# A change to a kernel

A Trainium2 kernel in raw Bass. Each change is traced through the code before it is run; then its result is given, and at the end why.

## The inputs

From the reference program:

~~~python
D_MODEL = 1024
BATCH = 1
SEQ = 512
DEPTH = 1
MEM_LEN = 256
EPS = 1e-6
POOL_WINDOWS = (2, 4, 8, 16)
POOL_GROUPS = len(POOL_WINDOWS)
POOL_GROUP_DIM = D_MODEL // 8
POOL_WIDTH = POOL_GROUPS * POOL_GROUP_DIM
MAX_WINDOW = max(POOL_WINDOWS)
SWA_HEAD_DIM = 64
SWA_HEADS = D_MODEL // SWA_HEAD_DIM
SWA_KV_HEADS = 2
SWA_GROUP = SWA_HEADS // SWA_KV_HEADS
SWA_WIDTH = SWA_HEADS * SWA_HEAD_DIM
SWA_KV_WIDTH = SWA_KV_HEADS * SWA_HEAD_DIM
WINDOW = 128
BLOCK = 128
ROPE_THETA = 10000.0
MEM_HEADS = 4
MEM_HEAD_DIM = D_MODEL // 8
MEM_WIDTH = MEM_HEADS * MEM_HEAD_DIM
N_BRANCHES = 3
IN_WIDTH = POOL_WIDTH + SWA_WIDTH + 2 * SWA_KV_WIDTH + MEM_WIDTH + N_BRANCHES * D_MODEL
PEER_HEADS = 8
N_KEYS = 128
N_EXPERTS = N_KEYS * N_KEYS
PEER_KEY_DIM = 256
PEER_HALF = PEER_KEY_DIM // 2
PEER_TOPK = 16
PEER_CHUNK = 128
NEG_INF = -1e30
kernel_name = "hybrid_pool_swa_mem_peer_block"
_drawn_inputs = setup_inputs
def setup_inputs(seed: int = 0) -> dict:
    key = jax.random.key(seed)
    ks = jax.random.split(key, 24)
    L, D = DEPTH, D_MODEL
    nrm = jax.random.normal
    x = nrm(ks[0], (BATCH, SEQ, D), jnp.float32)
    mem = nrm(ks[1], (BATCH, MEM_LEN, D), jnp.float32)
    positions = (jnp.arange(SEQ, dtype=jnp.int32)[None, :]
                 + jax.random.randint(ks[2], (BATCH, 1), 0, 1024, dtype=jnp.int32))
    return {
        "x": x,
        "mem": mem,
        "positions": positions,
        "norm1_g": 1.0 + 0.05 * nrm(ks[3], (L, D), jnp.float32),
        "mem_norm_g": 1.0 + 0.05 * nrm(ks[4], (L, D), jnp.float32),
        "w_in": nrm(ks[5], (L, D, IN_WIDTH), jnp.float32) * D ** -0.5,
        "w_pool": nrm(ks[6], (L, POOL_GROUPS, POOL_GROUP_DIM, POOL_GROUP_DIM), jnp.float32) * POOL_GROUP_DIM ** -0.5,
        "pool_scale": 1.0 + 0.1 * nrm(ks[7], (L, POOL_WIDTH), jnp.float32),
        "attn_sinks": 0.5 * nrm(ks[8], (L, SWA_HEADS), jnp.float32),
        "w_mem_kv": nrm(ks[9], (L, D, 2 * MEM_WIDTH), jnp.float32) * D ** -0.5,
        "w_branch_pool": nrm(ks[10], (L, POOL_WIDTH, D), jnp.float32) * POOL_WIDTH ** -0.5,
        "w_branch_swa": nrm(ks[11], (L, SWA_WIDTH, D), jnp.float32) * SWA_WIDTH ** -0.5,
        "w_branch_mem": nrm(ks[12], (L, MEM_WIDTH, D), jnp.float32) * MEM_WIDTH ** -0.5,
        "w_out": nrm(ks[13], (L, D, D), jnp.float32) * D ** -0.5,
        "norm2_g": 1.0 + 0.05 * nrm(ks[14], (L, D), jnp.float32),
        "peer_w_q": nrm(ks[15], (L, D, PEER_HEADS * PEER_KEY_DIM), jnp.float32) * D ** -0.5,
        "peer_sub_keys": nrm(ks[16], (L, PEER_HEADS, 2, N_KEYS, PEER_HALF), jnp.float32) * PEER_HALF ** -0.5,
        "peer_u": nrm(ks[17], (L, N_EXPERTS, D), jnp.float32) * D ** -0.5,
        "peer_v": nrm(ks[18], (L, N_EXPERTS, D), jnp.float32) * 0.5,
        "final_norm_g": 1.0 + 0.05 * nrm(ks[19], (D,), jnp.float32),
    }
def setup_inputs(seed=0):
    import zlib
    import numpy as np
    out = dict(_drawn_inputs(seed))
    spreads = {}
    factors = {'mem_norm_g': 3.722, 'attn_sinks': 8.0}
    for name, (base, spread) in spreads.items():
        noise = np.random.default_rng([zlib.crc32(name.encode()), seed]).standard_normal(out[name].shape)
        drawn = base * np.exp(spread * noise) if base else spread * noise
        out[name] = __import__('jax').numpy.asarray(drawn.astype(out[name].dtype))
    for name, factor in factors.items():
        out[name] = (out[name] * factor).astype(out[name].dtype)
    return out
~~~

## The kernel

This version passes the check below. Parts that the changes do not touch are left out, as marked.

~~~python
import math
from contextlib import ExitStack
import concourse.bass as bass
import numpy as np
from concourse import mybir
T, D, P = 512, 1024, 128
TT, KC = T // P, D // P
M = 256
MT = M // P
TD = T - P
DENSE = slice(P, T)
HEAD, WINDOW = 64, 128
POOL_WINDOWS = (2, 4, 8, 16)
PAD = max(POOL_WINDOWS)
PEER_H, TOPK, NKEYS = 8, 16, 128
HK = PEER_H * TOPK
NEXP = NKEYS * NKEYS
NI = NEXP // P
NEG = -1e30
BELOW = -3.0e38
EPS = 1e-6
S_KM, S_VM, S_K, S_V, S_POOL = 0, 4, 8, 9, 10
S_Q, S_QM, S_GATE = 14, 22, 26
GATE_CHUNKS = 5
S_OUT = S_GATE + GATE_CHUNKS * KC
S_PQ = S_OUT + KC
S_U = S_PQ + 2 * PEER_H
S_EV = S_U + NI
CHUNKS = S_EV + NI
# ... lines 30 to 36 stand in the diff
STAGE_T = 48
BLOCKS = TD // STAGE_T
PER = STAGE_T // TOK_I
GROUP = 8
SMALLS = 6
# ... lines 42 to 61 stand in the diff
    f32, f32r, f16, u32, i32 = (mybir.dt.float32, mybir.dt.float32r, mybir.dt.float16,
                                mybir.dt.uint32, mybir.dt.int32)
    ACT, ALU, AX = mybir.ActivationFunctionType, mybir.AluOpType, mybir.AxisListType
    with ExitStack() as ctx:
        arena_size = 212800
        arena = ctx.enter_context(nc.sbuf_tensor("arena", [P, arena_size], mybir.dt.uint8))
        arena_at = int(nc.sbuf_base) - arena_size
        assert arena_at % 32 == 0
        class Place:
            def __init__(self, at):
                self.at = at
            def __call__(self, name, shape, dt=f32):
                size = int(np.prod(shape)) * (2 if dt == f16 else 4)
                line = 512 if size % 512 == 0 else 64
                at = (arena_at + self.at + line - 1) // line * line
                t = nc.alloc_sbuf_tensor_at(name, [P] + list(shape), dt, offset=at)
                self.at = at - arena_at + size
                assert self.at <= arena_size, (name, self.at)
                return t
        keep = Place(0)
        x_sb = keep("x_sb", [TT, D])
        hT_hi = keep("hT_hi", [KC, T], f32r)
        hT_lo = keep("hT_lo", [KC, T], f32r)
        raw = keep("raw", [RAW, D])
        w_hi = keep("w_hi", [2, D], f32r)
        w_lo = keep("w_lo", [2, D], f32r)
        subkeys = keep("subkeys", [2 * PEER_H, NKEYS])
        abuf = Place(keep.at - 4 * 2 * PEER_H * NKEYS)("abuf", [4, TD])
        ident = keep("ident", [P])
        gains = keep("gains", [3, KC])
        pscale = keep("pscale", [4])
# ... lines 93 to 99 stand in the diff
        rstd = keep("rstd", [8])
        mx = keep("mx", [8])
        mcap = keep("mcap", [8])
        negm = keep("negm", [8])
        sdiff = keep("sdiff", [8])
        sexp = keep("sexp", [8])
        rsum = keep("rsum", [8])
        den = keep("den", [8])
        rinv = keep("rinv", [8])
        front = keep.at
        y = Place(front)
        yT_hi = y("yT_hi", [16, T], f32r)
        yT_lo = y("yT_lo", [16, T], f32r)
        s = Place(front)
# ... lines 114 to 118 left out
        assert s.at <= y.at
        a = Place(y.at)
# ... lines 121 to 139 left out
        p = Place(max(a.at, g.at))
# ... lines 141 to 145 left out
        prob1 = Place(max(a.at, g.at))("prob1", [TT, 2, 2 * WINDOW])
        assert TT * 2 * 2 * WINDOW * 4 <= p.at - max(a.at, g.at)
        prob = (prob0, prob1)
        r = Place(front)
        assert 4 * 4 * TD <= 4 * 2 * PEER_H * NKEYS
        IF = r("IF", [TT, HK])
        JF = r("JF", [TT, HK])
        FV = r("FV", [TT, HK])
        asel = r("asel", [HK])
        wsel = r("wsel", [HK])
        idx = r("idx", [2, HK], u32)
        x2n = Place(r.at)("x2n", [TT, D])
        gain2 = Place(r.at + 4 * TT * D)("gain2", [D])
# ... lines 159 to 179 stand in the diff
        G2 = o("G2", [GATE_PARTS, TD, 2], f16)
        eqI = o("eqI", [2, TOK_I, NKEYS], f16)
        ohJ = o("ohJ", [2, TOK_I, NKEYS], f16)
        ohI = o("ohI", [2, GATE_PARTS, TOK_I, NKEYS], f16)
        gstage = o("gstage", [2, NKEYS, STAGE_T])
        v = Place(late)
        a_in = v("a_in", [8, TD])
        g_in = v("g_in", [2, BLOCKS, GROUP, STAGE_T])
        wf = v("wf", [2, TD])
        wT_hi = v("wT_hi", [2, TD], f32r)
        wT_lo = v("wT_lo", [2, TD], f32r)
# ... lines 191 to 193 left out
        bank = [both01[:, 0:512], both01[:, 512:1024]]
# ... lines 195 to 199 left out
        raw_loaded = [sem(f"raw_loaded{i}") for i in range(RAW)]
# ... lines 201 to 224 left out
        sub_done, sub_read = sem("sub_done"), sem("sub_read")
# ... lines 226 to 234 left out
        gathered = [sem(f"gathered{i}") for i in range(SLOTS)]
# ... lines 236 to 249 left out
        def _(sp):
# ... lines 251 to 253 left out
            def load(n, slot, fresh=False):
                if not fresh:
                    sp.wait_ge(lo_ready, n - RAW + 1)
                sp.dma_start(raw[:, slot, :], stream[bass.ds(n, 1), :, :].rearrange("n p c -> p (n c)")
                             ).then_inc(raw_loaded[slot], 16)
            sp.dma_start(mem_sb[:, 0, :], dram["mem"][0:P, :]).then_inc(mem_loaded, 16)
            for n in range(2):
                load(n, n, fresh=True)
            for t in range(TT):
                sp.dma_start(x_sb[:, t, :], dram["x"][t * P:(t + 1) * P, :]).then_inc(x_loaded[t], 16)
            for n in range(2, RAW):
                load(n, n, fresh=True)
            smalls = [(pscale[:, :], dram["pscale"]),
                      (wpool[:, :, :], dram["wpool"]), (sinks[:, :], dram["sinks"].broadcast_to([P, 16])),
                      (freq[:, :], dram["freq"]), (pos_i[:, :], dram["positions"].broadcast_to([P, T])),
                      (subkeys[:, :, :], dram["subkeys"])]
            assert len(smalls) == SMALLS
# ... lines 271 to 283 stand in the diff
                             abuf[:, 2 * (dj % 2):2 * (dj % 2) + 2, :].rearrange("p n c -> p (n c)")
                             ).then_inc(a_stored[dj % 2], 16)
            def store_g(block, half, piece):
                q = NI // GROUP // 4
                rows = slice(piece * q * GROUP, (piece + 1) * q * GROUP)
                sp.dma_start(g_rows[piece * q:(piece + 1) * q, :, bass.ds(block, 1), :].rearrange(
                                 "g j b c -> j g (b c)"),
                             gstage[:, half, rows, :].rearrange("j (g i) t -> j g (i t)", i=GROUP)
                             ).then_inc(g_stored[half], 16)
            with sp.Fori(0, I_PLAIN // 2 - 2 + 1, 2) as j0:
                for k in range(RAW):
                    load(j0 * 2 + (first_u + k), (first_u + k) % RAW)
                    if k % 2:
                        store_a(j0, k // 2)
            def gate_block(b0, half, first=False):
                for k in range(PER):
                    at = I_PLAIN + half * PER + k
                    load(b0 * PER + (first_u + at), (first_u + at) % RAW)
                    if k % 2:
                        store_a(b0 * (PER // 2), at // 2)
                    if not first:
                        if k == 0:
                            sp.wait_ge(gate_read, b0 * (2 * PER) + (half * 2 * PER + 2))
# ... lines 307 to 313 left out
            def reload_a(j0, dj, fresh=False):
                slot = dj % 4
                if not fresh:
                    sp.wait_ge(weighted, j0 * 2 + (2 * dj - 6))
                sp.dma_start(a_in[:, 2 * slot:2 * slot + 2, :].rearrange("p n c -> p (n c)"),
                             a_rows[bass.ds(j0 + dj, 1), :, :].rearrange("n p c -> p (n c)")
                             ).then_inc(a_loaded[slot], 16)
            def reload_g(group, slot, done=None):
                if done is not None:
                    sp.wait_ge(weighted, done)
                sp.dma_start(g_in[:, slot, :, :, :].rearrange("j b i t -> j (b i t)"),
                             g_rows[bass.ds(group, 1), :, :, :].rearrange("g j b c -> j (g b c)")
                             ).then_inc(g_loaded[slot], 16)
            for k in range(I_TAIL):
                at = I_PLAIN + I_GATES + k
                load(first_u + at, (first_u + at) % RAW)
                if k % 2:
                    store_a(0, at // 2)
                if k == 0:
# ... lines 333 to 339 stand in the diff
                    for j in range(4):
                        if j < 2:
                            sp.wait_ge(a_stored[j], 32)
                        reload_a(0, j, fresh=True)
            for parity in range(2):
                sp.wait_ge(a_stored[parity], 16 * NI // 4)
            sp.dma_start(gfin[:, :], dram["gfin"].broadcast_to([P, D])).then_inc(gfin_loaded, 16)
            nxt = first_u + NI
            left = CHUNKS - nxt
            def value_step(j0, k, more=True, again=True):
                if more:
                    load(j0 * 2 + (nxt + k), (nxt + k) % RAW)
# ... lines 352 to 359 left out
            with sp.Fori(1, NI // 16 - 1) as b0:
# ... lines 361 to 364 left out
            for k in range(16):
# ... lines 366 to 368 left out
                value_step((NI - 16) // 2, k, more=i < left, again=i // 2 + 4 < NI // 2)
            for t in range(TT):
                sp.wait_ge(final_ready, t + 1)
                sp.dma_start(out[t * P:(t + 1) * P, :], x_sb[:, t, :]).then_inc(out_stored, 16)
            sp.wait_ge(out_stored, 16 * TT)
        @block.gpsimd
        def _(pool):
            step = Steps(pool, pool_step)
            step(pool.memset(ident[:, :], 0.0))
            pool.affine_select(out=ident[:, :], in_=ident[:, :], compare_op=ALU.not_equal, fill=1.0,
                               base=0, pattern=[[-1, P]], channel_multiplier=1).then_inc(consts, 1)
            step(pool.memset(mask[:, :, :], 0.0))
            for f in range(2):
                step(pool.affine_select(out=mask[:, f, :], in_=mask[:, f, :], compare_op=ALU.is_ge, fill=NEG,
                                        base=WINDOW, pattern=[[-1, 2 * WINDOW]], channel_multiplier=1))
                step(pool.affine_select(out=mask[:, f, :], in_=mask[:, f, :], compare_op=ALU.is_ge, fill=NEG,
                                        base=-1, pattern=[[1, 2 * WINDOW]], channel_multiplier=-1))
            step(pool.affine_select(out=mask[:, 0, :], in_=mask[:, 0, :], compare_op=ALU.is_ge, fill=NEG,
# ... lines 387 to 393 stand in the diff
            def low(n, k, pieces=1):
                pool.wait_ge(hi_ready, n + 1)
                for at in range(0, D, D // pieces):
                    cols = slice(at, at + D // pieces)
                    last = pool.tensor_tensor(w_lo[:, k % 2, cols], raw[:, k % RAW, cols],
                                              w_hi[:, k % 2, cols].bitcast(f32), ALU.subtract)
                last.then_inc(lo_ready, 1)
            with pool.Fori(0, QUARTERED - RAW + 1, RAW) as n0:
                for k in range(RAW):
                    low(n0 + k, k, pieces=4)
            with pool.Fori(QUARTERED, S_U // RAW * RAW - RAW + 1, RAW) as n0:
                for k in range(RAW):
                    low(n0 + k, k)
            for n in range(S_U // RAW * RAW, S_U):
                low(n, n)
            table = dram["stream"].rearrange("n p c -> (n p) c")
            def gather(g):
                if g == 0:
                    pool.wait_ge(ids_ready, 1)
                if g >= SLOTS:
                    pool.wait_ge(dotted, g - SLOTS + 1)
                pool.indirect_dma_start(rows[:, g % SLOTS, :], None, table,
                                        bass.IndirectOffsetOnAxis(idx[:, g // HK, g % HK:g % HK + 1], 0)
                                        ).then_inc(gathered[g % SLOTS], 16)
# ... lines 418 to 424 left out
        def _(pe):
# ... lines 426 to 459 left out
            def turn(src, tok_ready, base, k, first=False):
                if k >= 4 or not first:
                    pe.wait_ge(turned_lo, base + max(k - 3, 0))
# ... lines 463 to 468 left out
            def split_ready(base):
                return lambda k: pe.wait_ge(turned_lo, base + k + 1)
# ... lines 471 to 594 left out
            with pe.Fori(0, KC - 2 + 1, 2) as c0:
                for dc in range(2):
                    for b in range(3):
                        n = S_GATE + GATE_CHUNKS * dc + b
                        chunk(c0 * GATE_CHUNKS + n)
                        if b == 0:
                            pe.wait_ge(gated, c0 * 3 + (3 * dc + 3))
# ... lines 602 to 605 left out
                    pe.wait_ge(branch_read, c0 * 3 + (3 * dc + 3))
# ... lines 607 to 640 left out
            def queries(c0, dc, before=None):
                rn = R_PQ + dc
                chunk(c0 + (S_PQ + dc))
                pe.wait_ge(proj_read, c0 + (rn - 1))
                product(bank[rn % 2][:, :], (S_PQ + dc) % 2, hT, before=before)
            def sub_scores(c0, dc):
                b = dc % 2
                pe.wait_ge(proj_read, c0 + (R_PQ + dc + 1))
                pe.wait_ge(sub_read, c0 + (dc + 1))
# ... lines 650 to 652 left out
                last.then_inc(sub_done, 1)
# ... lines 654 to 668 left out
            pe.wait_ge(sub_read, 2 * PEER_H + 2)
# ... lines 670 to 677 left out
            with pe.Fori(0, I_GATES - 2 + 1, 2) as i0:
                for di in range(2):
                    experts(i0 + I_PLAIN, di)
                    for b in range(2):
# ... lines 682 to 684 left out
                        for tk in range(TOK_I // 2):
                            at = b * (TOK_I // 2) + tk
# ... lines 687 to 693 left out
            pe.wait_ge(gate_read, 2 * I_GATES + 2)
# ... lines 695 to 731 left out
        def _(act):
# ... lines 733 to 735 left out
            def split(base, loop=0):
                slot = base % RAW
                act.wait_ge(raw_loaded[slot], loop * (16 // RAW) + (base // RAW + 1) * 16)
                if base >= 2:
                    act.wait_ge(chunk_used, loop + (base - 1))
                act.activation(w_hi[:, base % 2, :], raw[:, slot, :], ACT.Copy).then_inc(hi_ready, 1)
# ... lines 742 to 760 left out
            def turn_high(gain, base, k):
                act.wait_ge(turned, base + k + 1)
# ... lines 763 to 880 left out
            with act.Fori(0, KC - 4 + 1, 4) as c0:
                for dc in range(4):
                    for q in range(GATE_CHUNKS):
                        base = S_GATE + GATE_CHUNKS * dc + q
                        split(base + 2, loop=c0 * GATE_CHUNKS)
                        if q == 0:
                            act.wait_ge(branch_read, c0 * 3 + (3 * dc + 3))
                        if q < 3:
                            act.wait_ge(chunk_used, c0 * GATE_CHUNKS + (base + 1))
                            act.activation(sg[:, q, :], bank[q][:, :], ACT.Sigmoid).then_inc(gated, 1)
                    act.wait_ge(merged, c0 + (dc + 1))
                    act.activation(mg_hi[:, bass.ds(c0 + dc, 1), :], part[:, 0:1, :], ACT.Copy).then_inc(merged_hi, 1)
            for k in range(KC - 1):
                split(S_OUT + k + 2)
# ... lines 895 to 897 left out
            split(S_OUT + KC - 1 + 2)
            for k in range(KC):
                turn_high(2, 2 * KC, k)
            with act.Fori(0, 2 * PEER_H - 4 + 1, 4) as c0:
                for dc in range(4):
                    base = S_PQ + dc
                    act.wait_ge(chunk_used, base + 1 + c0)
                    split(base + 2, loop=c0)
                    act.activation(qs[:, dc % 2, :], bank[(R_PQ + dc) % 2][:, :], ACT.Copy).then_inc(proj_read, 1)
            def gelu(i0, di):
                base = S_U + di
                split(base + 2, loop=i0)
                act.wait_ge(chunk_used, base + 1 + i0)
                if not (isinstance(i0, int) and i0 + di < 4):
                    if di % 2 == 0:
                        act.wait_ge(a_stored[di % 4 // 2], (i0 + di // 4 * 4) * 4)
                act.activation(abuf[:, di % 4, :], bank[6 + (R_U + di) % 2][:, 0:TD],
# ... lines 915 to 927 stand in the diff
                    if not first:
                        act.wait_ge(g_stored[half], b0 * (4 * 16))
                    for k in range(PER):
                        di = half * PER + k
                        gelu(b0 * (2 * PER) + I_PLAIN, di)
                        for b in range(2):
                            act.wait_ge(gate_mm, b0 * (4 * PER) + (2 * di + b + 1))
                            t0 = k * TOK_I + b * TOK_I // 2
                            act.activation(gstage[:, half, :, t0:t0 + TOK_I // 2].rearrange("p i t -> p t i"),
                                           bank[2 + b][:, :].rearrange("p (t i) -> p t i", i=NKEYS),
                                           ACT.Copy, scale=1.0 / GATE_SCALE).then_inc(gate_read, 1)
            gates_out(0, first=True)
            with act.Fori(1, BLOCKS // 2) as b0:
# ... lines 941 to 944 left out
            with act.Fori(I_PLAIN + I_GATES, NI - 7, 4) as i0:
                for di in range(4):
                    gelu(i0, di)
# ... lines 948 to 957 left out
            act.wait_ge(dotted, HK)
# ... lines 959 to 971 left out
        def _(dve):
# ... lines 973 to 977 left out
            def normalise(dst, src, t, col):
                dve.tensor_scalar(dst[:, t, :], src[:, t, :], rstd[:, col:col + 1], None, ALU.mult).then_inc(normed, 1)
# ... lines 980 to 984 left out
            for k in range(KC):
                dve.wait_ge(turned_hi, k + 1)
                dve.scalar_tensor_tensor(out=memT_lo[:, k, :], in0=bank[k][:, 0:M],
                                         scalar=gains[:, 1, k:k + 1], in1=memT_hi[:, k, :].bitcast(f32),
                                         op0=ALU.mult, op1=ALU.subtract).then_inc(turned_lo, 1)
# ... lines 990 to 1003 left out
            for made, (dst, quarter) in enumerate(((sinT, 0.0), (cosT, 0.25))):
# ... lines 1005 to 1011 left out
                dve.tensor_scalar(dst[:, :], turns, -limit, None, ALU.max).then_inc(angles, 1)
# ... lines 1013 to 1018 left out
            def turn_low(gain, base):
                for k in range(KC):
                    dve.wait_ge(turned_hi, base + k + 1)
                    dve.scalar_tensor_tensor(out=hT_lo[:, k, :], in0=bank[4 + k % 4][:, :],
                                             scalar=gains[:, gain, k:k + 1], in1=hT_hi[:, k, :].bitcast(f32),
                                             op0=ALU.mult, op1=ALU.subtract).then_inc(turned_lo, 1)
            turn_low(0, KC)
            dve.wait_ge(sines, 2)
            def rotate_bank(j, rn, dst):
                dve.wait_ge(swapped, j + 1)
                dve.tensor_tensor(dst, bank[rn % 2 if j < 3 else 0][:, :], cosT[:, :], ALU.mult).then_inc(proj_read, 1)
            def rotate(j, rn, dst, bank_done=False):
# ... lines 1031 to 1033 left out
                dve.tensor_tensor(dst, dst, swp[:, :], ALU.add).then_inc(rotated, 1)
            rotate(0, R_K, k_rot[:, :])
            def window(gi):
# ... lines 1037 to 1046 left out
                src, dst = sA, sB
                for lv in range(gi + 1):
                    sh = 1 << lv
                    step(dve.tensor_tensor(dst[:, PAD:], src[:, PAD:], src[:, PAD - sh:PAD + T - sh], ALU.add))
                    src, dst = dst, src
# ... lines 1052 to 1055 left out
                dve.tensor_tensor(ub[:, PAD:2 * PAD], dst[:, PAD:2 * PAD], ub[:, PAD:2 * PAD],
                                  ALU.add).then_inc(pooled, 1)
            def mix_low(gi):
                dve.wait_ge(y_hi, gi + 1)
                dve.scalar_tensor_tensor(out=yT_lo[:, gi, :], in0=bank[6 + gi % 2][:, :],
                                         scalar=pscale[:, gi:gi + 1], in1=yT_hi[:, gi, :].bitcast(f32),
                                         op0=ALU.mult, op1=ALU.subtract).then_inc(y_lo, 1)
# ... lines 1063 to 1068 left out
            def outputs_low(row, made):
                dve.wait_ge(y_hi, made)
                dve.tensor_tensor(yT_lo[:, row, :], bank[1][:, :], yT_hi[:, row, :].bitcast(f32),
                                  ALU.subtract).then_inc(y_lo, 1)
            for u in range(8):
# ... lines 1074 to 1077 left out
                for b in range(4):
# ... lines 1079 to 1081 left out
                    dve.tensor_tensor(pr[:, 2 * j:2 * j + 2, h, :],
                                      bank[2 + 2 * h + j][:, :].rearrange("p (n k) -> p n k", n=2), seen,
                                      ALU.add).then_inc(score_read, 1)
# ... lines 1085 to 1097 left out
                dve.tensor_tensor(pair[2], snk, pair[1], ALU.subtract).then_inc(capped, 1)
# ... lines 1099 to 1111 left out
            for u in range(4):
# ... lines 1113 to 1117 left out
                dve.tensor_scalar(negm[:, 0:TT], mx[:, 0:TT], -(P ** -0.5), None, ALU.mult).then_inc(capped, 1)
# ... lines 1119 to 1123 left out
                for n in range(TT):
                    dve.tensor_scalar(prob[u % 2][:, n, 0, :], prob[u % 2][:, n, 0, :], rinv[:, n:n + 1], None,
                                      ALU.mult).then_inc(prob_ready, 1)
# ... lines 1127 to 1131 left out
            with dve.Fori(0, KC) as c:
# ... lines 1133 to 1135 left out
                for q, b in enumerate((3, 5, 4)):
                    dve.tensor_tensor(part[:, q, :], sg[:, q, :], bank[b][:, :], ALU.mult).then_inc(branch_read, 1)
                dve.wait_ge(branch_read, c * 3 + 6)
                step(dve.tensor_tensor(part[:, 1, :], part[:, 1, :], part[:, 2, :], ALU.add))
                dve.tensor_tensor(part[:, 0, :], part[:, 0, :], part[:, 1, :], ALU.add).then_inc(merged, 1)
                dve.wait_ge(merged_hi, c + 1)
                dve.tensor_tensor(mg_lo[:, bass.ds(c, 1), :], part[:, 0:1, :],
                                  mg_hi[:, bass.ds(c, 1), :].bitcast(f32), ALU.subtract).then_inc(merged_lo, 1)
                dve.wait_ge(merged_lo, c + 1)
                assert step.made == per_turn
            step.value = first_step + per_turn * KC
            for t in range(TT):
# ... lines 1148 to 1151 left out
                for half in range(2):
                    cols = slice(half * 512, (half + 1) * 512)
                    last = dve.tensor_tensor(x_sb[:, t, cols], x_sb[:, t, cols], bank[2 * t + half][:, :], ALU.add)
                last.then_inc(x2_ready, 1)
            for t in range(TT):
                dve.wait_ge(std_ready, 1 + TT + t + 1)
                step(dve.reciprocal(rstd[:, t:t + 1], std[:, t:t + 1]))
# ... lines 1159 to 1247 stand in the diff
            step(dve.reciprocal(gsm[:, :], gsm[:, :]))
            dve.tensor_tensor(rows3, rows3, gsm[:, :].unsqueeze(2).broadcast_to([P, TT * PEER_H, TOPK]),
                              ALU.mult).then_inc(retrieved, 1)
            dve.wait_ge(spread, 3)
            def pairs(src):
                return src.unsqueeze(2).broadcast_to([P, TD, 2])
            dve.tensor_copy(I2[:, :, :], pairs(bank[2][:, 0:TD]))
            dve.tensor_copy(J2[:, :, :], pairs(bank[3][:, 0:TD]))
# ... lines 1256 to 1263 stand in the diff
            def one_hots(i0, di, first=False):
                toks = bass.ds(i0 * TOK_I + di * TOK_I, TOK_I)
                def over_keys(src):
                    return src.unsqueeze(2).broadcast_to(keys)
                dve.tensor_tensor(eqI[:, di % 2, :, :].rearrange(wide, e=2), ramp, over_keys(I2[:, toks, :]), ALU.is_equal)
                if not first:
                    dve.wait_ge(gate_mm, i0 * 2 + (2 * di - 2))
                dve.tensor_tensor(ohJ[:, di % 2, :, :].rearrange(wide, e=2), ramp, over_keys(J2[:, toks, :]), ALU.is_equal)
                dve.drain()
                for q in range(GATE_PARTS):
                    last = dve.tensor_tensor(ohI[:, di % 2, q, :, :].rearrange(wide, e=2),
                                             eqI[:, di % 2, :, :].rearrange(wide, e=2),
                                             over_keys(G2[:, q, toks, :]), ALU.mult)
                last.then_inc(hot_ready, 1)
            for di in range(SLOTS):
                one_hots(0, di, first=(di < 2))
                expert_dot(0, GATE_DOTS0 + di)
            with dve.Fori(SLOTS, I_GATES - SLOTS + 1, SLOTS) as i0:
# ... lines 1282 to 1289 stand in the diff
                if di % GROUP == 0:
                    dve.wait_ge(g_loaded[di // GROUP], i0 + 16)
                if not first:
                    dve.wait_ge(chunk_used, i0 + (S_EV + di - 1))
                tiles = "p (b t) -> p b t"
                dve.tensor_tensor(wf[:, di % 2, :].rearrange(tiles, b=BLOCKS),
                                  a_in[:, di % 8, :].rearrange(tiles, b=BLOCKS),
                                  g_in[:, di // GROUP, :, di % GROUP, :], ALU.mult).then_inc(weighted, 1)
                dve.wait_ge(weighted_hi, i0 + (di + 1))
                dve.tensor_tensor(wT_lo[:, di % 2, :], wf[:, di % 2, :], wT_hi[:, di % 2, :].bitcast(f32),
                                  ALU.subtract).then_inc(weighted_lo, 1)
            def value_dot(k):
                g = HK + k
                slot = g % SLOTS
                dve.wait_ge(gathered[slot], (g // SLOTS + 1) * 16)
                dve.wait_ge(dotted, g)
                if k == 0:
                    last = dve.tensor_scalar(both01[:, :], rows[:, slot, :], wsel[:, 0:1], None, ALU.mult)
                else:
# ... lines 1309 to 1325 stand in the diff
            dve.wait_ge(dotted, 2 * HK)
            dve.tensor_tensor(x_sb[:, 0, :], x_sb[:, 0, :], both01[:, :], ALU.add).then_inc(x3_ready, 1)
            for t in range(1, TT):
                if t < TT - 1:
                    dve.wait_ge(summed, TT - 1 + t)
                else:
                    dve.wait_ge(chunk_used, CHUNKS)
                for half in range(2):
                    cols = slice(half * 512, (half + 1) * 512)
                    last = dve.tensor_tensor(x_sb[:, t, cols], x_sb[:, t, cols], bank[2 * t + half][:, :], ALU.add)
                last.then_inc(x3_ready, 1)
            for t in range(TT):
                dve.wait_ge(final_std, t + 1)
                step(dve.reciprocal(rstd[:, t:t + 1], std[:, t:t + 1]))
                dve.scalar_tensor_tensor(out=x_sb[:, t, :], in0=x_sb[:, t, :], scalar=rstd[:, t:t + 1],
                                         in1=gfin[:, :], op0=ALU.mult, op1=ALU.mult).then_inc(final_ready, 1)
def layout(inputs):
# ... lines 1343 to 1354 left out
    vals = w_kv[:, 4 * P:].reshape(KC, P, T)
# ... lines 1356 to 1406 left out
~~~

## The check

Each version is built for the chip and then run in the instruction-level simulator with its race detector on. The run must end, and the outputs must be finite and agree with the reference within bounds. A version can fail by a data race, a semaphore race, a deadlock, NaN or inf, wrong values, a read of memory that it has not written, or a refusal by the build. The simulator fills memory that was never written with NaN and refuses most reads of bytes that still belong to an earlier tile.

## Change 1, to the kernel above

~~~diff
--- before.py
+++ after.py
@@ -30,7 +30,7 @@
 RAW = 4
 Q_ORDER = [q // 2 + 4 * (q % 2) for q in range(8)]
 R_KM, R_K, R_V, R_POOL, R_Q, R_QM, R_PQ, R_U = 0, 4, 5, 6, 10, 18, 22, 38
-I_PLAIN, I_GATES = 64, 48
+I_PLAIN, I_GATES = 60, 48
 I_SPREAD = 2
 I_TAIL = NI - I_PLAIN - I_GATES
 TOK_I = TD // I_GATES
@@ -42,20 +42,21 @@
 QUARTERED = 28
 AHEAD = 6
 SLOTS = 8
-TOP_DOTS, TAIL_DOTS = 12, 12
-GATE_DOTS0 = (TT - 1) * TOP_DOTS
-LATE_DOTS0 = GATE_DOTS0 + I_GATES + TAIL_DOTS
-GELU_I = 28
-GATHER_C = 14
+GATE_DOTS0 = 48
+TAIL_DOTS0 = GATE_DOTS0 + I_GATES
+EARLY = TT - 1
+DOT_LEAD, DOT_EVERY = 16, 2.6
+GELU_I = 4
+GATHER_C = 10
 def late_dots(i):
-    if i < GELU_I - 2:
-        return min(HK, LATE_DOTS0 + (i + 1) * 4 // 3)
-    return min(2 * HK, HK + max(0, i - GELU_I + 1) * 4 // 3)
+    return min(2 * HK, HK + max(0, i - GELU_I + 1) * 16 // 15)
 def gather_after(g):
-    if g < GATE_DOTS0:
-        return GATHER_C + 2 + g * 13 // 10
-    if g < LATE_DOTS0:
+    if g < GATE_DOTS0 + SLOTS:
+        return GATHER_C + max(0, g - 2) * 11 // 12
+    if g < TAIL_DOTS0 + SLOTS:
         return I_PLAIN + g - GATE_DOTS0 - SLOTS + 2
+    if g < HK:
+        return I_PLAIN + I_GATES + 2 + (g - TAIL_DOTS0 - SLOTS) * 3 // 4
     return NI - 4 + next(i for i in range(NI) if late_dots(i) > g)
 GATE_PARTS, GATE_SCALE = 2, 2.0 ** 15
 def build(nc, dram, out):
@@ -93,7 +94,7 @@
         sinks = keep("sinks", [16])
         freq = keep("freq", [2])
         iota_b = keep("iota_b", [NKEYS], f16)
-        iota_k = keep("iota_k", [TOPK])
+        grid16 = keep("grid16", [TOPK, TOPK], f16)
         eps = keep("eps", [1])
         ssum = keep("ssum", [8])
         std = keep("std", [8])
@@ -159,21 +160,23 @@
         rows = r("rows", [SLOTS, D])
         late = r.at
         assert late <= y.at
-        sc = r("sc", [TT, 2 * PEER_H, NKEYS])
+        sc = r("sc", [2 * PEER_H, NKEYS])
+        chosen = Place(r.at)("chosen", [2, PEER_H, TOPK, TOPK], f16)
         cand = r("cand", [PEER_H, TOPK * TOPK])
         cand2 = r("cand2", [PEER_H, TOPK * TOPK])
-        top = r("top", [PEER_H, 2, TOPK])
-        topi = r("topi", [PEER_H, 2, TOPK], u32)
-        topf = r("topf", [PEER_H, 2, TOPK])
+        top = r("top", [TT, 2 * PEER_H, TOPK])
+        topi = r("topi", [TT, 2 * PEER_H, TOPK], u32)
+        rest = r("rest", [EARLY, NKEYS])
+        top2 = r("top2", [2, PEER_H * TOPK, 2], f16)
         fin = r("fin", [PEER_H, TOPK])
         fpos = r("fpos", [HK], u32)
-        fsel = r("fsel", [HK], u32)
-        fself = r("fself", [HK])
+        fsel = r("fsel", [2, HK], u32)
+        fsel2 = r("fsel2", [2, HK], f16)
+        first_id = r("first_id", [HK])
         scur2 = cand2
         qs = r("qs", [2, T])
         o = Place(late)
         GT = o("GT", [TD])
-        R1 = o("R1", [TD])
         gsm = o("gsm", [TT * PEER_H])
         I2 = o("I2", [TD, 2], f16)
         J2 = o("J2", [TD, 2], f16)
@@ -271,13 +274,15 @@
             for dst, src in smalls:
                 sp.dma_start(dst, src).then_inc(small_loaded, 16)
             first_u = S_U + AHEAD
-            with sp.Fori(RAW, first_u // RAW * RAW - RAW + 1, RAW) as n0:
+            assert first_u % RAW == 0
+            with sp.Fori(RAW, S_OUT // RAW * RAW + RAW + 1, RAW) as n0:
                 for k in range(RAW):
                     load(n0 + k, k)
-            for n in range(first_u // RAW * RAW, first_u):
-                load(n, n % RAW)
             sp.wait_ge(chunk_used, S_OUT)
             sp.dma_start(gain2[:, :], dram["gain2"].broadcast_to([P, D])).then_inc(gain2_loaded, 16)
+            with sp.Fori(S_OUT // RAW * RAW + 2 * RAW, first_u - RAW + 1, RAW) as n0:
+                for k in range(RAW):
+                    load(n0 + k, k)
             def store_a(j0, dj):
                 sp.wait_ge(proj_read, j0 * 2 + (R_U + 2 + 2 * dj))
                 sp.dma_start(a_rows[bass.ds(j0 + dj, 1), :, :].rearrange("n p c -> p (n c)"),
@@ -333,7 +338,7 @@
                     sp.wait_ge(gate_read, BLOCKS * 2 * PER + 2)
                 if k < 4:
                     store_g(BLOCKS - 1, 1, k)
-                if k == 9:
+                if k == I_TAIL - 3:
                     for half in range(2):
                         sp.wait_ge(g_stored[half], 16 * 4 * BLOCKS // 2)
                     reload_g(0, 0)
@@ -387,7 +392,7 @@
                                     base=-WINDOW, pattern=[[1, 2 * WINDOW]], channel_multiplier=0))
             pool.iota(iota_b[:, :], pattern=[[1, NKEYS]], base=0, channel_multiplier=0,
                       allow_small_or_imprecise_dtypes=True)
-            pool.iota(iota_k[:, :], pattern=[[1, TOPK]], base=0, channel_multiplier=0,
+            pool.iota(grid16[:, :, :], pattern=[[1, TOPK], [0, TOPK]], base=0, channel_multiplier=0,
                       allow_small_or_imprecise_dtypes=True)
             pool.iota(rcnt[:, :, :], pattern=[[0, 4], [1, PAD]], base=1, channel_multiplier=0,
                       allow_small_or_imprecise_dtypes=True).then_inc(consts, 1)
@@ -915,13 +920,13 @@
                                ACT.Gelu_apprx_tanh).then_inc(proj_read, 1)
             for i in range(4):
                 gelu(0, i)
-            with act.Fori(4, I_PLAIN - 8 + 1, 4) as i0:
+            with act.Fori(4, I_PLAIN - 12 + 1, 4) as i0:
                 for di in range(4):
                     gelu(i0, di)
             act.wait_ge(shifted, 1)
             act.activation(FV[:, :, :], FV[:, :, :], ACT.Exp).then_inc(exp_final, 1)
-            for di in range(4):
-                gelu(I_PLAIN - 4, di)
+            for di in range(8):
+                gelu(I_PLAIN - 8, di)
             act.sem_inc(gate_read, 2)
             def gates_out(b0, first=False):
                 for half in range(2):
@@ -1159,89 +1164,131 @@
                 normalise(x2n, x_sb, t, t)
             turn_low(2, 2 * KC)
             dve.sem_inc(sub_read, 2)
-            with dve.Fori(0, 2 * PEER_H - 2 + 1, 2) as c0:
-                for dc in range(2):
-                    dve.wait_ge(sub_done, c0 + (dc + 1))
-                    dve.tensor_copy(sc[:, :, bass.ds(c0 + dc, 1), :],
-                                    bank[2 + dc][:, :].rearrange("p (t a n) -> p t a n", t=TT, a=1)
-                                    ).then_inc(sub_read, 1)
-            dve.wait_ge(sub_read, 2 * PEER_H + 2)
-            halves = [(h, q) for h in range(PEER_H) for q in range(2)]
-            hrow = lambda buf, h: buf[:, h, :]
-            s1 = lambda buf, h, q: buf[:, h, q * NKEYS:(q + 1) * NKEYS]
-            all2 = "p h (a b) -> p h a b"
-            def best(src, spare, vals, inds):
-                for s_, v_ in zip(src, vals):
-                    dve.max(v_[:, 0:8], s_)
-                dve.drain()
-                for s_, z_, v_, i_ in zip(src, spare, vals, inds):
-                    dve.max_index(i_[:, 0:8], v_[:, 0:8], s_)
-                    dve.match_replace(z_, v_[:, 0:8], s_, BELOW)
-                dve.drain()
-                for z_, v_ in zip(spare, vals):
-                    dve.max(v_[:, 8:16], z_)
-                dve.drain()
-                for z_, v_, i_ in zip(spare, vals, inds):
-                    dve.max_index(i_[:, 8:16], v_[:, 8:16], z_)
-                dve.drain()
+            def key_tops(c):
+                scores = [bank[2 + c % 2][:, t * P:(t + 1) * P] for t in range(TT)]
+                vals = [top[:, t, c, :] for t in range(EARLY)]
+                inds = [topi[:, t, c, :] for t in range(EARLY)]
+                dve.wait_ge(sub_done, c + 1)
+                for t in range(EARLY):
+                    dve.max(vals[t][:, 0:8], scores[t])
+                dve.drain()
+                for t in range(EARLY):
+                    dve.max_index(inds[t][:, 0:8], vals[t][:, 0:8], scores[t])
+                    dve.match_replace(rest[:, t, :], vals[t][:, 0:8], scores[t], BELOW)
+                dve.tensor_copy(sc[:, c, :], scores[EARLY]).then_inc(sub_read, 1)
+                dve.drain()
+                for t in range(EARLY):
+                    dve.max(vals[t][:, 8:16], rest[:, t, :])
+                dve.drain()
+                for t in range(EARLY):
+                    dve.max_index(inds[t][:, 8:16], vals[t][:, 8:16], rest[:, t, :])
+                dve.drain()
+            for c in range(2 * PEER_H - 1):
+                key_tops(c)
             dve.wait_ge(proj_read, R_U)
             dve.wait_ge(gain2_loaded, 16)
             dve.tensor_tensor(both01[:, :], x2n[:, 0, :], gain2[:, :], ALU.mult)
+            key_tops(2 * PEER_H - 1)
+            dve.wait_ge(sub_read, 2 * PEER_H + 2)
+            hrow = lambda buf, h: buf[:, h, :]
+            s1 = lambda buf, c: buf[:, c // 2, c % 2 * NKEYS:(c % 2 + 1) * NKEYS]
+            all2 = "p h (a b) -> p h a b"
             def expert_dot(k0, dk):
                 slot = dk % SLOTS
                 dve.wait_ge(gathered[slot], k0 * (16 // SLOTS) + (dk // SLOTS + 1) * 16)
                 dve.scalar_tensor_tensor(out=rows[:, slot, :], in0=rows[:, slot, :], scalar=1.0, in1=both01[:, :],
                                          op0=ALU.mult, op1=ALU.mult, accum_out=asel[:, bass.ds(k0 + dk, 1)]
                                          ).then_inc(dotted, 1)
+            work, dots = -DOT_LEAD, None
+            def spend(us):
+                nonlocal work, dots
+                if dots is not None:
+                    work += us
+                    if work >= dots * DOT_EVERY and dots < GATE_DOTS0:
+                        expert_dot(0, dots)
+                        dots += 1
+            def best(src, spare, vals, inds, us):
+                for s_, v_ in zip(src, vals):
+                    dve.max(v_[:, 0:8], s_)
+                    spend(us)
+                dve.drain()
+                for s_, z_, v_, i_ in zip(src, spare, vals, inds):
+                    dve.max_index(i_[:, 0:8], v_[:, 0:8], s_)
+                    dve.match_replace(z_, v_[:, 0:8], s_, BELOW)
+                    spend(2 * us)
+                dve.drain()
+                for z_, v_ in zip(spare, vals):
+                    dve.max(v_[:, 8:16], z_)
+                    spend(us)
+                dve.drain()
+                for z_, v_, i_ in zip(spare, vals, inds):
+                    dve.max_index(i_[:, 8:16], v_[:, 8:16], z_)
+                    spend(us)
+                dve.drain()
             grid = [P, PEER_H, TOPK, TOPK]
-            flat = [P, HK, TOPK]
-            pick = cand[:, :, :].rearrange("p h (k a) -> p (h k) a", a=TOPK)
             pick4 = cand[:, :, :].rearrange(all2, a=TOPK)
-            def retrieve(t, dots):
-                srow = lambda h, q: sc[:, t, 2 * h + q, :]
-                best([srow(h, q) for h, q in halves], [s1(scur2, h, q) for h, q in halves],
-                     [top[:, h, q, :] for h, q in halves], [topi[:, h, q, :] for h, q in halves])
-                dve.tensor_copy(topf[:, :, :, :], topi[:, :, :, :])
-                dve.tensor_tensor(pick4, top[:, :, 0, :].unsqueeze(3).broadcast_to(grid),
-                                  top[:, :, 1, :].unsqueeze(2).broadcast_to(grid), ALU.add)
-                dve.drain()
-                for k in dots[:len(dots) // 3]:
-                    expert_dot(0, k)
+            both_q = [P, 2 * PEER_H, TOPK, TOPK]
+            by_two = [P, 2 * PEER_H * TOPK, TOPK // 2, 2]
+            picked = chosen[:, :, :, :, :].rearrange("p q h a k -> p (q h) a k")
+            def retrieve(t):
+                if t >= EARLY:
+                    best([sc[:, c, :] for c in range(2 * PEER_H)], [s1(cand2, c) for c in range(2 * PEER_H)],
+                         [top[:, t, c, :] for c in range(2 * PEER_H)],
+                         [topi[:, t, c, :] for c in range(2 * PEER_H)], 0.3)
+                tops = top[:, t, :, :].rearrange("p (h q) k -> p h q k", q=2)
+                ids = topi[:, t, :, :].rearrange("p (h q) k -> p h q k", q=2)
+                for q in range(2):
+                    dve.tensor_copy(top2[:, q, :, :].rearrange("p (h a) e -> p h a e", a=TOPK),
+                                    ids[:, :, q, :].unsqueeze(3).broadcast_to([P, PEER_H, TOPK, 2]))
+                dve.tensor_tensor(pick4, tops[:, :, 0, :].unsqueeze(3).broadcast_to(grid),
+                                  tops[:, :, 1, :].unsqueeze(2).broadcast_to(grid), ALU.add)
+                spend(3.1)
+                dve.drain()
                 best([hrow(cand, h) for h in range(PEER_H)], [hrow(cand2, h) for h in range(PEER_H)],
                      [hrow(fin, h) for h in range(PEER_H)],
-                     [fpos[:, h * TOPK:(h + 1) * TOPK] for h in range(PEER_H)])
-                for k in dots[len(dots) // 3:len(dots) * 2 // 3]:
-                    expert_dot(0, k)
+                     [fpos[:, h * TOPK:(h + 1) * TOPK] for h in range(PEER_H)], 0.43)
                 dve.tensor_tensor(FV[:, t, :].rearrange("p (h k) -> p h k", h=PEER_H), fin[:, :, :],
                                   fin[:, :, 0:1].broadcast_to([P, PEER_H, TOPK]), ALU.subtract)
+                dve.tensor_scalar(fsel[:, 0, :], fpos[:, :], 4, None, ALU.logical_shift_right)
+                dve.tensor_scalar(fsel[:, 1, :], fpos[:, :], TOPK - 1, None, ALU.bitwise_and)
+                dve.drain()
+                dve.tensor_copy(fsel2[:, :, :], fsel[:, :, :])
+                spend(2.5)
+                dve.drain()
+                dve.tensor_tensor(picked, fsel2[:, :, :].rearrange("p q (h k) -> p (q h) k", k=TOPK).unsqueeze(2)
+                                  .broadcast_to(both_q),
+                                  grid16[:, :, :].unsqueeze(1).broadcast_to(both_q), ALU.is_equal)
+                spend(2.4)
+                dve.drain()
+                pairs2 = chosen[:, :, :, :, :].rearrange("p q h a (k e) -> p (q h a) k e", e=2)
+                dve.tensor_tensor(pairs2, pairs2,
+                                  top2[:, :, :, :].rearrange("p q n e -> p (q n) e").unsqueeze(2).broadcast_to(by_two),
+                                  ALU.mult)
+                spend(2.4)
+                dve.drain()
+                for left in (8, 4, 2):
+                    dve.tensor_tensor(picked[:, :, 0:left, :], picked[:, :, 0:left, :], picked[:, :, left:2 * left, :],
+                                      ALU.add)
+                    spend(0.2 * left)
+                    dve.drain()
                 for q, dst in ((0, IF), (1, JF)):
-                    if q == 0:
-                        dve.tensor_scalar(fsel[:, :], fpos[:, :], 4, None, ALU.logical_shift_right)
-                        dve.drain()
-                    else:
-                        dve.tensor_scalar(fsel[:, :], fpos[:, :], TOPK - 1, None, ALU.bitwise_and)
-                        dve.drain()
-                    dve.tensor_copy(fself[:, :], fsel[:, :])
-                    dve.drain()
-                    dve.tensor_tensor(pick, fself[:, :].unsqueeze(2).broadcast_to(flat),
-                                      iota_k[:, :].unsqueeze(1).broadcast_to(flat), ALU.is_equal)
-                    dve.drain()
-                    dve.tensor_tensor(pick4, pick4, topf[:, :, q, :].unsqueeze(2).broadcast_to(grid), ALU.mult)
-                    dve.drain()
-                    dve.tensor_reduce(dst[:, t, :], pick, AX.X, ALU.add)
-                    dve.drain()
-                for k in dots[len(dots) * 2 // 3:]:
-                    expert_dot(0, k)
-            retrieve(0, [])
+                    dve.tensor_tensor(dst[:, t, :].rearrange("p (h k) -> p h k", k=TOPK),
+                                      chosen[:, q, :, 0, :], chosen[:, q, :, 1, :], ALU.add)
+                dve.drain()
+                spend(0.6)
+            retrieve(0)
             for q, first_row in enumerate((CHUNKS * P, S_EV * P)):
-                dve.tensor_scalar(fself[:, :], IF[:, 0, :], float(P), float(first_row), ALU.mult, ALU.add)
-                dve.drain()
-                dve.tensor_tensor(idx[:, q, :], fself[:, :], JF[:, 0, :], ALU.add)
+                dve.tensor_scalar(first_id[:, :], IF[:, 0, :], float(P), float(first_row), ALU.mult, ALU.add)
+                dve.drain()
+                dve.tensor_tensor(idx[:, q, :], first_id[:, :], JF[:, 0, :], ALU.add)
                 dve.drain()
             dve.sem_inc(ids_ready, 1)
+            dots = 0
             for t in range(1, TT):
-                retrieve(t, range((t - 1) * TOP_DOTS, t * TOP_DOTS))
+                retrieve(t)
             dve.drain().then_inc(shifted, 1)
+            for k in range(dots, GATE_DOTS0):
+                expert_dot(0, k)
             dve.wait_ge(exp_final, 1)
             rows3 = FV[:, :, :].rearrange("p t (h k) -> p (t h) k", k=TOPK)
             step(dve.reduce_sum(gsm[:, :], rows3, AX.X))
@@ -1256,8 +1303,8 @@
             dve.tensor_scalar(G2[:, 0, :, :], pairs(bank[4][:, 0:TD]), GATE_SCALE, None, ALU.mult)
             dve.tensor_scalar(GT[:, :], bank[4][:, 0:TD], GATE_SCALE, None, ALU.mult).then_inc(spread_read, 1)
             dve.wait_ge(spread_read, 1)
-            step(dve.tensor_tensor(R1[:, :], GT[:, :], G2[:, 0, :, 0], ALU.subtract))
-            step(dve.tensor_copy(G2[:, 1, :, :], pairs(R1[:, :])))
+            step(dve.tensor_tensor(GT[:, :], GT[:, :], G2[:, 0, :, 0], ALU.subtract))
+            step(dve.tensor_copy(G2[:, 1, :, :], pairs(GT[:, :])))
             keys = [P, TOK_I, NKEYS // 2, 2]
             ramp = iota_b[:, :].rearrange("p (n e) -> p n e", e=2).unsqueeze(1).broadcast_to(keys)
             wide = "p t (n e) -> p t n e"
@@ -1282,8 +1329,8 @@
                 for di in range(SLOTS):
                     one_hots(i0, di)
                     expert_dot(i0, GATE_DOTS0 + di)
-            for k in range(TAIL_DOTS):
-                expert_dot(0, GATE_DOTS0 + I_GATES + k)
+            for k in range(TAIL_DOTS0, HK):
+                expert_dot(0, k)
             def weigh(i0, di, first=False):
                 if di % 2 == 0:
                     dve.wait_ge(a_loaded[di // 2 % 4], i0 * 2 + (di // 8 + 1) * 16)
@@ -1309,17 +1356,14 @@
                     last = dve.scalar_tensor_tensor(out=both01[:, :], in0=rows[:, slot, :], scalar=wsel[:, k:k + 1],
                                                     in1=both01[:, :], op0=ALU.mult, op1=ALU.add)
                 last.then_inc(dotted, 1)
-            dots = LATE_DOTS0
+            dots = HK
             for i in range(NI):
                 weigh(i // 16 * 16, i % 16, first=(i < 2))
                 if i == GELU_I:
                     dve.wait_ge(selected, 1)
                     step(dve.tensor_tensor(wsel[:, :], asel[:, :], FV[:, 0, :], ALU.mult))
                 while dots < late_dots(i):
-                    if dots < HK:
-                        expert_dot(0, dots)
-                    else:
-                        value_dot(dots - HK)
+                    value_dot(dots - HK)
                     dots += 1
             assert dots == 2 * HK
             dve.wait_ge(gfin_loaded, 16)
~~~

### Trace

1. Hunks in order.
 - Constants: I_PLAIN 64→60, new dot counts, GELU_I 4, GATHER_C 10, new `late_dots` and `gather_after`.
 - `grid16` [16,16] f16 replaces `iota_k`.
 - The `r` buffers are resized, `chosen` is laid over `cand`, and `R1` goes from `o`.
 - SP: the load loop is split around the gain2 DMA, and the reloads move to k == I_TAIL - 3.
 - Pool: a new iota. ACT: exp moves four gelus earlier relative to the end.
 - DVE: `key_tops` reads banks 2/3 directly, `retrieve` is rewritten, dots are interleaved by `spend`, GT is updated in place, and dots up to 127 precede `weigh`.

2. Chunk numbers: S_GATE=26, S_OUT=66, S_PQ=74, S_U=90, S_EV=218, CHUNKS=346, first_u=96 (96%4=0). TOK_I=8, PER=6, I_TAIL=20.

3. SP loads. The first loop has n0=4..68 (stop 69), so chunks 4..71. The second has 72..92, so chunks 72..95: contiguous. Can load(71) block the gain2 wait in a cycle? It needs lo_ready 68, that is low(67), whose split(67) waits chunk_used≥66. The gain2 wait is also chunk_used≥66, and chunk 65 needs no later load. No cycle. gain2 lies at rows offset 16384, inside yT_hi's range; its guard is still `sp.wait_ge(chunk_used, S_OUT)`, so the y readers are finished.

4. Loops under I_PLAIN=60. SP j0=0..28 step 2 gives 60 loads. ACT i0=4..48 gives gelus through 51, then `gelu(52, 0..7)` gives 52..59. For di=4, split base 96 with loop 52 waits 208+400=608=38·16, which is chunk 148's load (148//4+1=38). The abuf wait is (52+4)*4=224=14 stores of parity 0, the last being j=26 (i=52,53). Correct. Gate blocks start at 60+12b, a multiple of 4; the tail is i0=108..120. SP parity at//2 starts at 30, even. PE's plain loop is left out.

5. Space. The keep region grows: with an aligned base, iota_b ends at 91200, grid16 occupies 91648..92160, rinv ends at 92896, and yT begins at 93184 instead of 92160, so 1024 more. Then late=93184+40960=134144, and y.at=158720. In `o`: GT 135680, gsm 135808, I2 from 136192 to 137728, J2 139264, G2 142336, eqI 146432, ohJ 150528, ohI 158720, gstage 207872, under 212800. The `r` buffers beyond late shrink from 58368 to about 42500 bytes. The a, g and p totals cannot be formed; they see 1024 bytes of growth.

6. Does moving qs hit a live buffer? ACT writes qs after `act.wait_ge(chunk_used, base + 1 + c0)`, at base 74, when the S_OUT products have ended, so merged and y operands are dead. sc, top and rest are written only after sub_done. gstage, written over top and topi, follows gate_mm, which follows hot_ready and so the end of retrieval.

7. `key_tops`. sub_scores(c) needs sub_read≥c+1; the seed is 2, so it needs key_tops through c-2, the last user of that bank. The increment sits on the copy of token 3. Are the earlier PSUM reads covered? All max, max_index and match_replace reads of `scores` are issued before it on DVE, and the Trainium skill's PSUM page states VectorE's queue is strict FIFO. The later passes read `rest`, not the bank. A drain ends each call, so `rest` is reusable. PSUM reads as f32 are legal, and max_index pairs are excepted from the single-PSUM-input rule.

8. both01 written before key_tops(15). `dve.wait_ge(proj_read, R_U)` =38 covers all 16 query reads of banks 0/1. Does that wait cycle? Query 15 needs PE past sub_scores(14) at most, which needs sub_read 15; key_tops 0..14 give 17. sub_scores(15) needs 16. No cycle. x2n and gain2 overlap rows, but gather(0) waits ids_ready, signalled later by the same DVE stream, right behind a `dve.drain()`.

9. `retrieve` arithmetic. grid16[a,k]=a from pattern [[1,16],[0,16]]. picked[qh,a,k]=(fsel2[qh,k]==a). pairs2 views (q h a)=256 rows, 8, 2; top2 holds the id of each (q,h,a) twice, so the multiply leaves id·match. Adding halves 8, 4, 2 over a, then rows 0 and 1, gives the chosen id; at most 127, exact in f16. The candidate position is 16a+b, so >>4 and &15 match q=0 and q=1.

10. Aliasing in `retrieve`. chosen is 2·8·16·16·2=8192 bytes, exactly cand. Its first write follows the drain at the end of `best`; later passes of `best` read cand2. Each of is_equal, multiply and the halvings is followed by a drain, and `retrieve` ends with one before the next pick4 write. top2, fsel2 and first_id are each written then drained before reading. Token 3 uses `sc`, filled by key_tops, with cand2 as spare.

11. Gathers before shifted. g=0..47 have gather_after at most 10+45*11//12=51. ACT stops at shifted after gelu 51, having split expert chunk 53, so reading the position as a chunk index, 51 is reachable. Each needs dotted≥g-7, supplied by earlier dots. Leftover dots precede exp_final's wait but use the same gathers. ids_ready at position 10 depends only on query work, so a stalled Pool cannot hold it. Pool's interleaving lines are left out.

12. Gate and tail dots. g=48..55 sit at 52..58, g=56..103 at 62..109, g=104..127 at 110..127: monotone. Gate dot 56 runs at i=8 and needs position 62, split by gelu 60 at i=0. Tail gathers need no weigh step, so DVE finishing 128 dots before `weigh` closes no loop. The slot index 48%8=0 matches the Fori wait 2·i0+112.

13. Value dots. late_dots(4)=129, first after selected and wsel at i=4; ACT's dotted≥128 is already met by then, though its neighbouring lines are left out. gather(128) is at 124+4=128, i.e. EV chunk 0, while weigh(4) requires EV chunk 2 used. g=136 is needed at i=12, position chunk 8, and its slot is freed at i=4. late_dots reaches 256 at i=123, so the assert holds.

14. SP reloads at k=17 wait for every g_stored before overwriting `o`; GT, G2 and the one-hots are dead. In-place GT follows spread_read≥1 and each `step`.

15. No fault is found. The riskiest new access is f16 `chosen` over `cand`, closed by the drains after `best` and each fold; next is the bank release in `key_tops`, closed by the increment on the last bank read. Residual risk is the unseen p region and the Pool and ACT lines. A pass is forecast.

Verdict before the run: it passes the check (chance of passing: 80 in 100).

### Result

The version passed the check. It also gave the right result on a Trainium2 chip.

## Why change 1 passed

A near version deadlocked:

~~~text
DeadlockException: Deadlock detected!
simulate(): machine quiescent with 34 timeline(s) still parked — deadlock:
  core 0 I-1378: parked on SemWait { wait: SyncWait { sync_type: semaphore, id: 173, ant_name: Some("dotted"), wait_mode: sem_ge_imm, wait_value: Some(40), wait_reg: None }, receive_overhead_ns: 8 }
  core 0 I-4600: parked on SemWait { wait: SyncWait { sync_type: semaphore, id: 105, ant_name: Some("lo_ready"), wait_mode: sem_ge_reg, wait_value: None, wait_reg: Some("PE_tmp_4580") }, receive_overhead_ns: 29 }
[cut]
~~~

From that version to this one:

~~~diff
--- before.py
+++ after.py
@@ -921,11 +921,11 @@
             for i in range(4):
                 gelu(0, i)
-            with act.Fori(4, I_PLAIN - 8 + 1, 4) as i0:
+            with act.Fori(4, I_PLAIN - 12 + 1, 4) as i0:
                 for di in range(4):
                     gelu(i0, di)
             act.wait_ge(shifted, 1)
             act.activation(FV[:, :, :], FV[:, :, :], ACT.Exp).then_inc(exp_final, 1)
-            for di in range(4):
-                gelu(I_PLAIN - 4, di)
+            for di in range(8):
+                gelu(I_PLAIN - 8, di)
             act.sem_inc(gate_read, 2)
             def gates_out(b0, first=False):
@@ -1288,4 +1288,6 @@
                 retrieve(t)
             dve.drain().then_inc(shifted, 1)
+            for k in range(dots, GATE_DOTS0):
+                expert_dot(0, k)
             dve.wait_ge(exp_final, 1)
             rows3 = FV[:, :, :].rearrange("p t (h k) -> p (t h) k", k=TOPK)
@@ -1294,6 +1296,4 @@
             dve.tensor_tensor(rows3, rows3, gsm[:, :].unsqueeze(2).broadcast_to([P, TT * PEER_H, TOPK]),
                               ALU.mult).then_inc(retrieved, 1)
-            for k in range(dots, GATE_DOTS0):
-                expert_dot(0, k)
             dve.wait_ge(spread, 3)
             def pairs(src):
~~~

The riskiest spot is the ring of ACT, Pool, PE and DVE around `exp_final`. `spend` starts at -16 and collects 31 in each of three `retrieve` calls, plus 24 in the best pass for token 3: 101 in all. Dot n fires at 2.6n, so dots 0 to 38 run (98.8) and dot 39 (101.4) does not. `dotted` is then 39. Gather 47 waits `dotted` ≥ 47 - 8 + 1 = 40, the value in the message for I-1378.

In the near version the nine leftover dots stood behind `dve.wait_ge(exp_final, 1)`. ACT's Exp stood behind gelu 55. `gather_after(47)` is 51, so Pool, stuck in that gather, likely makes no low part for chunks beyond it; the second parked wait, on `lo_ready` with a PE register, fits this. PE then cannot feed the gelus all the way through 55, Exp is never reached, and DVE never issues dot 39.

Here `expert_dot(0, k)` for `range(dots, GATE_DOTS0)` runs before `dve.wait_ge(exp_final, 1)`, so gathers through 55 get the dots they need without Exp. The Exp also moved to after gelu 51, which, if position 51 comes after the low part of expert chunk 51 (Pool's interleaving lines are left out), does not lie behind that gather. Whether either edit alone suffices is not run. The deciding rule, that a wait must not stand ahead of the work its signaller needs, follows from the code and the message.

The trace in hindsight. The forecast was right. Step 11 decided it: it placed gathers through 47 at position 51 at most, saw ACT stop after gelu 51, and noted that leftover dots precede the `exp_final` wait. It did not count that only 39 dots run before `shifted`, so it missed that gather 47 alone is one dot short, and step 15 ranked `chosen` and `key_tops` as riskier.



Step 11 rested on Pool's left-out interleaving and on an unproved claim that `ids_ready` depends only on query work. Step 13 rested partly on left-out ACT neighbours, and step 5 on an unseen p region. The passing check and the right result on the chip settle these for this version.

To carry over. When work is spread over an in-order stream by a budget, count how many items run before each cross-engine wait, and check that leftover items do not stand behind a wait whose signaller needs chunks queued behind a gather that waits on those items.
